# A change to a kernel

A Trainium2 kernel in raw Bass. Each change is traced through the code before it is run; then its result is given, and at the end why.

## The inputs

From the reference program:

~~~python
D_MODEL = 1024
BATCH = 1
SEQ = 128
DEPTH = 2
DEC_BATCH = 1
DEC_SEQ = 128
PAST_LEN = 128
GRID_W = 64
N_EVEN = (DEPTH + 1) // 2
N_ODD = DEPTH // 2
A_WIDTH = D_MODEL // 2
A_HEAD = 64
A_HEADS = A_WIDTH // A_HEAD
DECAY_LORA = 64
ICLR_LORA = 64
GATE_LORA = 128
GN_EPS = 64e-5
B_WIDTH = D_MODEL - A_WIDTH
CONV_W = 31
A_COLS = 3 * A_WIDTH + 2 * DECAY_LORA + 2 * ICLR_LORA + GATE_LORA
A_SPLITS = (A_WIDTH, 2 * A_WIDTH, 3 * A_WIDTH, 3 * A_WIDTH + 2 * DECAY_LORA,
            3 * A_WIDTH + 2 * DECAY_LORA + 2 * ICLR_LORA)
EVEN_IN = A_COLS + 2 * B_WIDTH
C_HEAD = 64
C_HEADS = D_MODEL // (2 * C_HEAD)
C_INNER = C_HEADS * 2 * C_HEAD
ROPE_BASE = 10000.0
RMS_EPS = 1e-5
N_GROUPS = 4
EXPERTS_PER_GROUP = 8
N_EXPERTS = N_GROUPS * EXPERTS_PER_GROUP
TOP_K_INNER = 2
EXPERT_FF = 256
LN_EPS = 1e-5
DEEPNORM_ALPHA = (2 * DEPTH) ** 0.25
DEEPNORM_BETA = (8 * DEPTH) ** -0.25
F32 = jnp.float32
kernel_name = 'hybrid_rwkv7_conformer_diffattn_hmoe_dit_step'
~~~

The reference program's inputs, by name, type and shape:

~~~text
x_prompt: float32 [1, 128, 1024]
x_sample: float32 [1, 128, 1024]
state_wkv: float32 [1, 1, 2, 8, 64, 64]
cache_k: float32 [1, 1, 128, 8, 128]
cache_v: float32 [1, 1, 128, 8, 128]
c: float32 [1, 1024]
c_ctx: float32 [1024]
mod_w: float32 [2, 1024, 6144]
mod_b: float32 [2, 6144]
ln1_g: float32 [2, 1024]
ln1_b: float32 [2, 1024]
ln2_g: float32 [2, 1024]
ln2_b: float32 [2, 1024]
ev_in_w: float32 [1, 1024, 2944]
ev_pw_b: float32 [1, 1024]
ev_ts_mu: float32 [1, 1920]
ev_w0: float32 [1, 2, 512]
ev_w_up: float32 [1, 2, 64, 512]
ev_a0: float32 [1, 2, 512]
ev_a_up: float32 [1, 2, 64, 512]
ev_g_up: float32 [1, 128, 512]
ev_k_k: float32 [1, 512]
ev_k_a: float32 [1, 512]
ev_r_k: float32 [1, 8, 64]
ev_gn_g: float32 [1, 512]
ev_gn_b: float32 [1, 512]
ev_dw_w: float32 [1, 31, 512]
ev_dw_b: float32 [1, 512]
ev_cln_g: float32 [1, 512]
ev_cln_b: float32 [1, 512]
ev_out_w: float32 [1, 1024, 1024]
od_in_w: float32 [1, 1024, 3072]
od_lq1: float32 [1, 64]
od_lk1: float32 [1, 64]
od_lq2: float32 [1, 64]
od_lk2: float32 [1, 64]
od_subln_g: float32 [1, 128]
od_out_w: float32 [1, 1024, 1024]
rg_w: float32 [2, 1024, 4]
rg_b: float32 [2, 4]
re_w: float32 [2, 1024, 32]
re_b: float32 [2, 32]
ffn_w_gate: float32 [2, 32, 1024, 256]
ffn_w_up: float32 [2, 32, 1024, 256]
ffn_w_down: float32 [2, 32, 256, 1024]
~~~

## The kernel

This version passes the check below. Parts that the changes do not touch are left out, as marked.

~~~python
from contextlib import ExitStack
import numpy as np
import concourse.bass as bass
from concourse import mybir
F32 = mybir.dt.float32
I32 = mybir.dt.int32
ALU = mybir.AluOpType
ACT = mybir.ActivationFunctionType
AX = mybir.AxisListType.X
P = 128
D = 1024
KT = D // P
T = 128
NS = 2
H = 8
HD = 64
# ... lines 17 to 20 left out
GN_EPS = 64e-5
# ... lines 22 to 25 left out
NE = NG * EPG
FF = 256
# ... lines 28 to 74 left out
class Banks:
    def __init__(self, ps, banks, filled, drained):
        self.ps, self.banks, self.filled, self.drained = ps, banks, filled, drained
        self.no, self.by, self.nth, self.order = {}, {}, {}, []
        self.count = {e: 0 for e in drained}
        self.seen = {}
    def add(self, key, by):
        assert key not in self.no, key
        self.no[key] = len(self.order)
        self.order.append(key)
        self.by[key] = by
        self.count[by] += 1
        self.nth[key] = self.count[by]
    def bank(self, key):
        return self.ps[:, self.banks[self.no[key] % len(self.banks)], :]
    def wait_free(self, pe, key):
        n = self.no[key] - len(self.banks)
        if n >= 0:
            old = self.order[n]
            pe.wait_ge(self.drained[self.by[old]], self.nth[old])
    def wait_filled(self, eng, key):
        eng.wait_ge(self.filled, self.no[key] + 1)
    def drained_by(self, ins, key):
        by = self.by[key]
        self.seen[by] = self.seen.get(by, 0) + 1
        assert self.seen[by] == self.nth[key], key
        ins.then_inc(self.drained[by], 1)
    def wait_drained(self, eng, key):
        eng.wait_ge(self.drained[self.by[key]], self.nth[key])
def copy3(eng, BK, key, hT, s, k0):
# ... lines 105 to 107 left out
    if BK.by[key] == "act":
        BK.drained_by(eng.activation(dst, src, ACT.Copy), key)
    else:
        BK.drained_by(eng.tensor_copy(dst, src), key)
class Steps:
    def __init__(self, eng, sem):
        self.eng, self.sem, self.n = eng, sem, 0
    def inc(self, ins):
        self.n += 1
        ins.then_inc(self.sem, 1)
        return self.n
    def wait(self, n=None):
        self.eng.wait_ge(self.sem, self.n if n is None else n)
    def link(self, ins):
        self.inc(ins)
        self.wait()
# ... lines 124 to 127 left out
def build(nc, a, o):
    ctx = ExitStack()
    sems = {}
    def S(name):
        if name not in sems:
            sems[name] = ctx.enter_context(nc.semaphore(name))
        return sems[name]
    arena = ctx.enter_context(nc.sbuf_tensor("arena", [P, ARENA], F32))
    meta = ctx.enter_context(nc.sbuf_tensor("meta", [1, 1, M_ALL], I32))
    ps = ctx.enter_context(nc.psum_tensor("ps", [P, 8, 512], F32))
    top = [0]
    def region(n):
        at = top[0]
        top[0] += n
        assert top[0] <= ARENA, top[0]
        return at
    def view(at, n, pattern=None, **sizes):
        v = arena[:, at:at + n]
# ... lines 146 to 150 left out
    hT = view(region(KT * 256), KT * 256, "p (k n) -> p k n", k=KT)
# ... lines 152 to 160 left out
    cond = view(region(KT * 32), KT * 32, "p (k n) -> p k n", k=KT)
    small = view(region(320), 320)
# ... lines 163 to 167 left out
    def sv(at, n, pattern=None, **sizes):
        assert at + n <= SCR, (at + n, SCR)
        return view(scr + at, n, pattern, **sizes)
    ident = cst[:, C_ID:C_ID + P]
    SU, SL = cst[:, C_SU:C_SU + P], cst[:, C_SL:C_SL + P]
    UI, LI = cst[:, C_UI:C_UI + P], cst[:, C_LI:C_LI + P]
    blk = cst[:, C_BLK:C_BLK + P]
    iota = cst[:, C_IOTA:C_IOTA + P]
# ... lines 176 to 182 stand in the diff
    for c in range(4):
        chunk(("mod", 0, c), a["mod_w"][0, c], 512, ("mod", 0, c))
    for c in range(6):
        n = min(4, 23 - 4 * c) * P
        last = 4 * c + n // P - 1
        key = ("pa", last) if last < NPA else ("pb", (last - NPA - 1) // 2 if (last - NPA) % 2 else (last - NPA) // 2)
        src = a["ev_in_w"][:, c * 4096:c * 4096 + 8 * n]
        chunk(("evin", c), src, n, key)
    for c in range(4, 12):
        chunk(("mod", 0, c), a["mod_w"][0, c], 512, ("mod", 0, c))
    for c in range(4):
        chunk(("mod", 1, c), a["mod_w"][1, c], 512, ("mod", 1, c))
    for c in range(4, 12):
        chunk(("mod", 1, c), a["mod_w"][1, c], 512, ("mod", 1, c))
    for c in range(2):
        chunk(("out", 0, c), a["ev_out_w"][c], 512, ("mix", 0, 1, c))
# ... lines 199 to 201 left out
    for c in range(2):
        chunk(("out", 1, c), a["od_out_w"][c], 512, ("mix", 1, 1, c))
    at_chunk = {name: i for i, (name, *_) in enumerate(chunks)}
    ring_ld = [S(f"ring_loaded{i}") for i in range(3)]
    ASIDE = {("mod", 0, 3): 8192, ("evin", 0): 0, ("evin", 1): 4096}
    in_ring = [i for i, (name, *_) in enumerate(chunks) if name not in ASIDE]
    turn = {i: r for r, i in enumerate(in_ring)}
    def slot(name):
        i = at_chunk[name]
        cols = chunks[i][2]
        v = sv(PRE + ASIDE[name], 4096) if name in ASIDE else ring[:, turn[i] % 3, :]
        return v[:, 0:8 * cols].rearrange("p (k n) -> p k n", k=KT)
    def wait_chunk(pe, name):
        if name in ASIDE:
            pe.wait_ge(S("loaded_" + "_".join(map(str, name))), 16)
        else:
            r = turn[at_chunk[name]]
            pe.wait_ge(ring_ld[r % 3], 16 * (r // 3 + 1))
# ... lines 220 to 228 left out
    def plan_mod(l, c):
        BK.add(("mod", l, c), "dve")
    def plan_fold(l, c):
        if c // 2 in (2, 5):
            BK.add(("gate", l, c), "act")
# ... lines 234 to 241 left out
        for h2 in range(2):
# ... lines 243 to 247 left out
    for key in PROJECTION:
# ... lines 249 to 252 left out
    LAG = 5
    rest = [(0, c) for c in range(4, 12)] + [(1, c) for c in range(12)]
    SPAN = LAG * (len(UNITS) - 1) + len(STEPS)
    beside0 = {k: [] for k in range(SPAN)}
    for k, lc in zip(list(range(5)) + list(range(6, 36, 2)), rest):
        beside0[k].append(("mod",) + lc)
        beside0[k + 1].insert(0, ("fold",) + lc)
    for k, z in ((3, 0), (10, 1)):
        beside0[k].append(("fin", z))
    for k, z in ((5, 0), (16, 1)):
# ... lines 263 to 278 stand in the diff
        [("new", 0), ("old", ("turn", 5)), "fill", ("old", 5)],
        [("new", ("turn", 1)), "fill", ("new", 1), ("old", 6)],
# ... lines 281 to 287 stand in the diff
            elif kind[0] == "new" and new < len(UNITS):
                WKV += [(part, new) if part in STEPS else ("turn", new, part[1]) for part in kind[1:]]
            elif kind[0] == "old" and old >= 0:
                WKV += [(part, old) if part in STEPS else ("turn", old, part[1]) for part in kind[1:]]
            WKV.append(("conv", 2 if kind == "fill" else 1))
        WKV += [key for key in beside0[k] if key not in fill]
    WKV[WKV.index(("gram", 0)) + 1:WKV.index(("gram", 0)) + 1] = [("start",), ("bonus",)]
    for key in WKV:
        kind = key[0]
# ... lines 297 to 304 left out
        elif kind in range(LEVELS):
# ... lines 306 to 316 left out
        elif kind == "mod":
            plan_mod(*key[1:])
        elif kind == "fold":
            plan_fold(*key[1:])
        elif kind in ("fT", "st"):
            BK.add(key, "act")
# ... lines 323 to 334 stand in the diff
    def plan_moe(l):
        for s in range(NS):
            for h2 in range(2):
                BK.add(("xT", f"e{l}", s, h2), "act" if s == 0 or h2 == 0 else "dve")
# ... lines 339 to 346 left out
        for h2 in range(2):
# ... lines 348 to 352 left out
    for h2 in range(2):
# ... lines 354 to 360 left out
    def attention_order():
        for n in range(len(PAIRS1) + 1):
            if n == 8:
                yield "mix", 1, 0, 0
# ... lines 365 to 377 left out
    for key in ATT:
# ... lines 379 to 406 left out
    gnp = sv(PA_at + 1792, 1024, "p (g n) -> p g n", g=2)
    fint = view(gbc_at + 1024, 1024, "p (t c n) -> p t c n", t=AT, c=2)
    finq = sv(PA_at + 2816, 1024, "p (g t c n) -> p g t c n", g=2, t=AT, c=2)
    OB = sv(12032, 1024, "p (s n) -> p s n", s=NS)
    VT = sv(13056, 1024, "p (s n) -> p s n", s=NS)
# ... lines 412 to 417 left out
    LX = sv(PRE + 4096, 3072, "p (q b i n) -> p q b i n", q=2, b=2, i=4)
# ... lines 419 to 424 left out
    yb, tb = view(gbc_at + 1024, 512), view(gbc_at + 1536, 512)
# ... lines 426 to 429 left out
    bon = small[:, 32:48]
    fsc = small[:, 48:64].rearrange("p (z t s) -> p z t s", z=2, t=AT)
    st8 = small[:, 64:112]
    bns = small[:, 112:144]
    lns = small[:, 144:160]
    zl = sv(0, 2048, "p (s n) -> p s n", s=NS)
# ... lines 436 to 457 left out
    def ev(at, n, pattern=None, **sizes):
# ... lines 459 to 487 left out
    def _(sp):
# ... lines 489 to 505 left out
        for i in range(6, FIRST_OF_1 + 1):
            if i == 8:
                BK.wait_filled(sp, ("mod", 0, 3))
                sp.dma_start(S0, a["s0t"]).then_inc(S("ld_s0"), 16)
            load_chunk(sp, i)
        for l in range(2):
            BK.wait_filled(sp, ("mix", l, 1, 1))
            sp.dma_start(rw, a["r_w"][l].rearrange("p (k n) -> p k n", k=KT)).then_inc(S("ld_rw"), 16)
# ... lines 514 to 554 left out
    def _(pool):
# ... lines 556 to 564 left out
        own = Steps(pool, S("pool_steps"))
# ... lines 566 to 570 left out
        own.wait()
# ... lines 572 to 576 left out
        pool.dma_start(gnp, a["ev_gn"].partition_broadcast(P)).then_inc(S("ld_gn"), 16)
        states = 0
        for n, (l, c) in enumerate(MOD_ORDER[7:], 7):
            bias_load(n)
            while states < 4 and BK.no[("st", states)] < BK.no[("mod", l, c)]:
                z, q = states // 2, states % 2
                BK.wait_drained(pool, ("st", states))
                pool.dma_start(o["state"][z, 4 * q:4 * q + 4].rearrange("h v k -> v h k"),
                               STS[0:HD, states % 2, :].rearrange("v (h k) -> v h k", h=4))\
# ... lines 586 to 595 left out
        for l in range(2):
            for part in (2, 5):
                q = 32 * gate_slot(l, part)
                BK.wait_drained(pool, ("gate", l, 2 * part + 1))
                pool.dma_start(gates_hbm[gate_slot(l, part)], gaterow[q:q + NS, :]).then_inc(S("gates_kept"), 16)
        def gate_load(l, w, s):
            pool.dma_start(gbc[:, s, :], gates_hbm[gate_slot(l, 2 if w == 0 else 5), s].partition_broadcast(P))\
                .then_inc(S(f"ld_gbc{s}"), 16)
        BK.wait_filled(pool, ("cT", 1))
        pool.wait_ge(S("conv_read"), 1)
# ... lines 606 to 612 stand in the diff
            BK.wait_drained(pool, ("mix", l, 1, 1))
            for s in range(NS):
                gate_load(l, 1, s)
            pool.dma_start(rb, a["r_b"][l].partition_broadcast(P)).then_inc(S("ld_rb"), 16)
            ln_load(l, 1)
# ... lines 618 to 631 left out
    def _(pe):
        def mod(l, c):
            key = ("mod", l, c)
            wait_chunk(pe, key)
            BK.wait_free(pe, key)
            w, bank = slot(key), BK.bank(key)
            for k in range(KT):
# ... lines 639 to 642 left out
        def fold(l, c):
            part, half = c // 2, c % 2
            pick = cst[:, C_SEL:C_SEL + 2 * P:P]
            if part in (2, 5):
                key = ("gate", l, c)
                BK.wait_free(pe, key)
                BK.wait_drained(pe, ("mod", l, c))
# ... lines 650 to 652 left out
            elif half:
                key = ("modT", l, part)
                BK.wait_free(pe, key)
                BK.wait_drained(pe, ("mod", l, c))
                for k in range(KT):
# ... lines 658 to 673 left out
        def project_out(l, s, n):
            if n == 0:
                for h2 in range(2):
                    BK.wait_drained(pe, ("oT", l, s, h2))
            key = ("mix", l, s, n)
            if s == 0:
                wait_chunk(pe, ("out", l, n))
            BK.wait_free(pe, key)
            for k in range(KT):
                mm = pe.matmul(BK.bank(key), hT[:, k, s * T:(s + 1) * T], slot(("out", l, n))[:, k, :],
# ... lines 684 to 692 stand in the diff
            mod(0, c)
            fold(0, c)
        pe.wait_ge(S("ld_x"), 32)
        x_transposes("m0")
        wait_hT("m0")
        for key in PROJECTION:
# ... lines 699 to 708 left out
            if kind == "V":
                transposes(key, [V_[:, t, key[1] * T:(key[1] + 1) * T] for t in range(AT)])
# ... lines 711 to 713 left out
            if kind in ("pa", "pb"):
                tiles = [key[1]] if kind == "pa" else [NPA + 2 * key[1], NPA + 2 * key[1] + 1]
                for n, i in enumerate(tiles):
                    wait_chunk(pe, ("evin", i // 4))
                    for k in range(KT):
                        mm = pe.matmul(bank[:, n * 256:n * 256 + 256],
                                       slot(("evin", i // 4))[:, k, (i % 4) * P:(i % 4 + 1) * P],
                                       hT[:, k, :], start=(k == 0), stop=(k == KT - 1))
            elif kind == "w":
                _, s, z = key
                mm = pe.matmul(bank, PA[64 * z:64 * z + 64, 0, s * T:(s + 1) * T], wup[64 * z:64 * z + 64, :],
# ... lines 725 to 793 left out
        def wkv_level(u, j):
# ... lines 795 to 821 left out
            else:
# ... lines 823 to 825 left out
                for i in range(4):
                    mm = pe.matmul(BK.bank(key)[:, i * HD:(i + 1) * HD], lt[i], now[:, i, P:P + HD], start=True, stop=True)
                mm.then_inc(filled, 1)
        def wkv_start(u, half):
            s, z, q = UNITS[u]
            for i in (half, half + 2):
                b, t, h = 64 * half, 2 * q + i // 2, 4 * q + i
                mm = pe.matmul(ps[:, 6 + s, h * HD:(h + 1) * HD], OPS[b:b + 64, z, t, s, 1, :], S0[b:b + 64, z, t, :],
                               start=False, stop=False, skip_group_check=True)
# ... lines 835 to 840 stand in the diff
                          start=(z == 0 and h == 0), stop=False, skip_group_check=True)
            if s == 1:
                pe.wait_ge(S("y_done"), u)
                wkv_start(u, 0).then_inc(S("y_even"), 1)
        def wkv_out(u):
# ... lines 846 to 850 left out
            for i in range(4):
                h = 4 * q + i
                mm = pe.matmul(ps[:, 6 + s, h * HD:(h + 1) * HD], MAT[:, q, i, 1, :], LX[:, q, LEVELS % 2, i, P:P + HD],
                               start=False, stop=(z == 1), skip_group_check=True)
            mm.then_inc(S("y_done"), 1)
        def wkv_final(z, half):
# ... lines 857 to 859 left out
            for t in range(AT):
                for c in range(2):
                    mm = pe.transpose(BK.bank(key)[:, (2 * t + c) * HD:(2 * t + c + 1) * HD],
                                      fint[b:b + 64, t, c, :], ident[b:b + 64, b:b + 64])
            mm.then_inc(filled, 1)
        def wkv_state(u):
            s, z, q = UNITS[u]
            key = ("st", u)
            BK.wait_free(pe, key)
            BK.wait_drained(pe, ("fT", z, 1))
            for i in range(4):
                fin = finq[:, i % 2, 2 * q + i // 2]
                h, dst = 4 * q + i, BK.bank(key)[0:HD, i * HD:(i + 1) * HD]
                pe.matmul(dst, LX[:, q, LEVELS % 2, i, P:P + HD], fin[:, 0, :], start=True, stop=False)
                mm = pe.matmul(dst, VT[:, s, h * HD:(h + 1) * HD], fin[:, 1, :], start=False, stop=True)
            mm.then_inc(filled, 1)
        def wkv_gate(s):
            key = ("g", s)
            BK.wait_free(pe, key)
            pe.wait_ge(S("lora"), 2)
            pe.matmul(BK.bank(key), PA[:, 2, s * T:(s + 1) * T], gup, start=True, stop=True).then_inc(filled, 1)
        for key in WKV:
# ... lines 882 to 896 left out
            elif kind == "mod":
                mod(*key[1:])
            elif kind == "fold":
                fold(*key[1:])
            elif kind == "fT":
                wkv_final(*key[1:])
            elif kind == "st":
                wkv_state(key[1])
            elif kind == "cln" and key[2] == 0:
                pe.wait_ge(S("conv"), CONV_W * AT)
                transposes(("cT", key[1]), [CONV[:, t, key[1] * T:(key[1] + 1) * T] for t in range(AT)])
            elif kind == "g":
# ... lines 909 to 917 stand in the diff
        def moe(l):
            for s in range(NS):
                pe.wait_ge(S("x_new"), norm_no(l, 0, s) + 1)
                for h2 in range(2):
# ... lines 922 to 927 left out
                for k in range(KT):
                    mm = pe.matmul(BK.bank(key)[:, 0:36], hT[:, k, s * T:(s + 1) * T], rw[:, k, :],
                                   start=(k == 0), stop=(k == KT - 1))
                mm.then_inc(filled, 1)
                for h2 in range(2):
                    transposes(("hb", l, s, h2), [hT[:, 4 * h2 + n, s * T:(s + 1) * T] for n in range(4)])
# ... lines 934 to 971 left out
            def scatter(n, last=False):
                pe.wait_ge(S(f"y_read{l}"), n + 2)
# ... lines 974 to 983 left out
            with pe.Fori(0, steps) as n:
# ... lines 985 to 994 left out
                pe.wait_ge(S(f"y_read{l}"), n + 1)
# ... lines 996 to 1041 left out
        for h2 in range(2):
# ... lines 1043 to 1072 left out
        def values(n):
# ... lines 1074 to 1077 left out
            for m in range(4):
                hh = 2 * hp + m
                for i in range(s + 1):
                    own_v = QKV[:, s, 2 * D + hh * P:2 * D + (hh + 1) * P]
                    vals = CV[:, hh * P:(hh + 1) * P] if (s, i) == (1, 0) else own_v
                    at = (m % 2) * (s + 1) + i
# ... lines 1084 to 1095 left out
        for key in ATT:
# ... lines 1097 to 1106 left out
        BK.wait_drained(pe, ("oT", 1, 1, 0))
# ... lines 1108 to 1110 left out
        BK.wait_drained(pe, ("oT", 1, 1, 1))
# ... lines 1112 to 1115 left out
    def _(act):
        A = nc.scalar.activation
        own = Steps(act, S("act_steps"))
        def take(key):
            BK.wait_filled(act, key)
            return BK.bank(key)
        def copy(key, out, n=512):
            BK.drained_by(A(out, take(key)[:, 0:n], ACT.Copy), key)
        def modulated(key, s, k0, l, part):
# ... lines 1125 to 1130 left out
            BK.drained_by(ins, key)
        def rsqrt(out, src, ready, n, done):
            act.wait_ge(S(ready), n)
            own.link(A(out, src, ACT.Ln))
            A(out, out, ACT.Exp, scale=-0.5).then_inc(S(done), 1)
        def gate_row(l, c):
            part, half = c // 2, c % 2
            if part in (2, 5):
                key, q = ("gate", l, c), 32 * gate_slot(l, part)
                BK.drained_by(A(gaterow[q:q + 2, half * 512:half * 512 + 512], take(key)[q:q + 2, :], ACT.Copy), key)
# ... lines 1141 to 1147 left out
        def projected(i):
# ... lines 1149 to 1154 left out
            BK.drained_by(A(PA[:, i, :], bank[:, 0:256], ACT.Copy, scale=nvec[:, TILES[i]:TILES[i] + 1]), key)
# ... lines 1156 to 1178 left out
        def learning_rate(z, tp):
# ... lines 1180 to 1184 left out
            BK.drained_by(ins, ("a", z, tp))
        def decays(z, t):
# ... lines 1187 to 1194 left out
            BK.drained_by(ins, ("cum", z, t))
# ... lines 1196 to 1228 left out
        for s in range(NS):
            copy(("V", s), VT[:, s, :])
# ... lines 1231 to 1233 left out
        def wkv_rhs(u):
            for half in range(2):
                key = ("rhs", u, half)
                src = take(key)[:, 0:2 * HD].rearrange("p (i n) -> p i n", i=2)
                BK.drained_by(A(LX[:, UNITS[u][2], 0, half::2, P:P + HD], src, ACT.Copy), key)
        def wkv_state(u):
            key, q = ("st", u), UNITS[u][2]
            bank = take(key)
# ... lines 1242 to 1247 stand in the diff
                wkv_rhs(key[1])
            elif kind == LEVELS - 2:
                wkv_turned(key[1], LEVELS - 1)
            elif kind == "turn":
                wkv_turned(*key[1:])
            elif kind == "fold":
# ... lines 1254 to 1256 left out
            elif kind == "st":
                wkv_state(key[1])
            elif kind == "cln" and key[2] == 1:
                c = key[1]
                rsqrt(st8[:, 32 + c:33 + c], st8[:, 34 + c:35 + c], "cln_var", c + 1, "cln_rstd")
            elif kind == "cln" and key[2] == 3:
# ... lines 1263 to 1273 stand in the diff
        copy3(act, BK, ("oT", 0, 1, 0), hT, 1, 0)
        def moe(l):
            norm_rsqrt(l, 0, 0)
            for h2 in range(2):
# ... lines 1278 to 1290 left out
            act.sem_inc(S(f"y_read{l}"), 1)
            def gathered(n):
                act.wait_ge(S(f"gathered{l}"), n * 2 + 1)
                A(xg[:, 0:4, :].rearrange("p k n -> p (k n)"), ps[:, 4, :], ACT.Copy).then_inc(S(f"xg_act{l}"), 1)
            gathered(0)
            with act.Fori(0, steps) as n:
                act.wait_ge(S(f"gu1_done{l}"), n + 2)
                A(hid[:, 0, :], ps[:, 6, 0:256], ACT.Exp, scale=-1.0).then_inc(S(f"gate_exp{l}"), 1)
                gathered(n + 1)
                act.wait_ge(S(f"turned{l}"), n + 1)
                A(tH, ps[:, 7, 0:256], ACT.Copy).then_inc(S(f"tH{l}"), 1)
                act.wait_ge(S(f"scattered{l}"), n + 1)
                A(tG, ps[:, 7, 256:512], ACT.Copy).then_inc(S(f"tG{l}"), 1)
                act.wait_ge(S(f"down{l}"), n * 2 + 3)
                A(ysb[:, 0:512], ps[:, 4, :], ACT.Copy).then_inc(S(f"y_read{l}"), 1)
# ... lines 1306 to 1319 left out
        def keys_out(key, dst):
            BK.drained_by(A(dst, take(key).rearrange("p (h n) -> p h n", h=4), ACT.Copy), key)
        for h2 in range(2):
# ... lines 1323 to 1329 left out
        def exps(n):
            s, hp = PAIRS1[n]
            nk = T * (s + 1)
            for z in range(2):
# ... lines 1334 to 1343 left out
                BK.drained_by(ins, ("sc", s, hp, z))
        exps(0)
        for n in range(len(PAIRS1) + 1):
            if n >= 1:
# ... lines 1348 to 1352 left out
                BK.drained_by(A(ATb[:, b, 0:w], take(("aT", s, hp))[:, 0:w], ACT.Copy), ("aT", s, hp))
# ... lines 1354 to 1364 left out
    def _(dve):
        V = nc.vector
        TT, TS, STT = V.tensor_tensor, V.tensor_scalar, V.scalar_tensor_tensor
        own = Steps(dve, S("dve_steps"))
        mods = [0]
        def take(key):
            BK.wait_filled(dve, key)
            return BK.bank(key)
        def sig(ins, name):
            ins.then_inc(S(name), 1)
        def mod(l, c):
# ... lines 1376 to 1378 left out
            bank = take(("mod", l, c))
# ... lines 1380 to 1384 left out
            BK.drained_by(TT(dst, bank, bias_at(n), ALU.add), ("mod", l, c))
        def fold(l, c):
            part = c // 2
            if c % 2 and part not in (2, 5):
                key = ("modT", l, part)
                src = take(key)[:, 0:16]
                dst = modT[:, l, part].rearrange("p k s -> p (k s)")
                BK.drained_by(TS(dst, src, 1.0 if part in (1, 4) else 0.0, None, ALU.add), key)
        def modulated(key, s, k0, l, part):
            bank = take(key)
            BK.wait_drained(dve, ("modT", l, part + 1))
            for n in range(4):
                k = k0 + n
                ins = TS(hT[:, k, s * T:(s + 1) * T], bank[:, n * P:(n + 1) * P], modT[:, l, part + 1, k, s:s + 1],
                         modT[:, l, part, k, s:s + 1], ALU.mult, ALU.add)
            BK.drained_by(ins, key)
        def gated_half(l, w, s, z, half, src):
# ... lines 1402 to 1408 stand in the diff
                own.inc(ins)
            else:
                sig(ins, "sums_read")
                dve.wait_ge(S("sums_read"), l * NS + s + 1)
                own.wait()
        def layer_norm(l, w, s, z, src=None):
            n = norm_no(l, w, s)
            for half in range(2 if src else 0):
                gated_half(l, w, s, z, half, src(half))
            own.link(STT(z[:, s, :], x[:, s, :], ALPHA, z[:, s, :], ALU.mult, ALU.add))
            for half in range(2):
                own.inc(V.bn_stats(bns[:, half * 6:half * 6 + 6], z[:, s, half * 512:(half + 1) * 512]))
            own.wait()
            own.link(V.bn_aggr(lns[:, 0:2], bns[:, 0:12].rearrange("p (n c) -> p n c", c=6)))
            sig(TS(lns[:, 4 + s:5 + s], lns[:, 1:2], LN_EPS, None, ALU.add), "ln_var")
            dve.wait_ge(S("ld_ln"), 16 * (l * 2 + w + 1))
            own.link(STT(z[:, s, :], z[:, s, :], lns[:, 0:1], lnp[:, 0, :], ALU.subtract, ALU.mult))
            dve.wait_ge(S("ln_rstd"), n + 1)
            sig(STT(x[:, s, :], z[:, s, :], lns[:, 8 + s:9 + s], lnp[:, 1, :], ALU.mult, ALU.add), "x_new")
# ... lines 1428 to 1435 left out
        pairs = lambda at: condw[:, at:at + 16].rearrange("p (k s) -> p k s", s=NS)
        sig(TT(cond[:, :, 0:NS], pairs(32), pairs(16), ALU.mult), "cond")
        for c in range(2):
            mod(0, c)
            fold(0, c)
# ... lines 1441 to 1473 left out
        def gate_one(t):
            dve.wait_ge(S("eg"), t + 1)
            sig(TS(eg[:, t, :], eg[:, t, :], EXP_MAX, 1.0, ALU.min, ALU.add), "eg_one")
        def gated(t):
# ... lines 1478 to 1482 left out
            BK.drained_by(ins, ("pb", t))
        def add_w0(s, z):
            BK.drained_by(TT(lw[:, s, z, :], take(("w", s, z)), w0b[:, z, :], ALU.add), ("w", s, z))
# ... lines 1486 to 1500 left out
        def keys(z):
# ... lines 1502 to 1505 left out
            own.wait()
# ... lines 1507 to 1522 left out
        for tp in range(2):
            bank = take(("ss", tp))
            if tp == 0:
                BK.wait_filled(dve, ("ss", 1))
            BK.drained_by(TS(sq[:, tp * 512:(tp + 1) * 512], bank, 1e-24, None, ALU.max), ("ss", tp))
# ... lines 1528 to 1533 left out
        gate_one(0)
# ... lines 1535 to 1538 left out
        gate_one(1)
        centres(1)
        gated(1)
        def operands(z):
            BK.wait_drained(dve, ("cum", z, 3))
            for s in range(NS):
                f, at0 = (1, 0) if (z == 0) == (s == 1) else (0, 128)
                own.inc(V.tensor_copy(fsc[:, z, :, s], FG[:, f, z, :, s, at0]))
            BK.wait_filled(dve, ("cum", 1, 3))
            up, dn = ((0, slice(1, 129)), (1, slice(1, 129))) if z == 0 else ((1, slice(0, 128)), (0, slice(0, 128)))
            pre = (0, slice(0, 128)) if z == 0 else (1, slice(1, 129))
            for c, (src, (f, r)) in enumerate([(KK, pre), (R_, up), (Ab[:, z], dn), (KZ[:, z], dn)]):
                out = OPS[:, z, :, :, c, :].rearrange("p t s n -> p (t s) n")
                sig(TT(out, src.rearrange("p t (s n) -> p (t s) n", s=NS),
# ... lines 1553 to 1561 stand in the diff
            dve.wait_ge(S("ld_s0"), 16)
            for z in range(2):
                for t in range(AT):
                    ins = TS(S0[:, z, t, :], S0[:, z, t, :], fsc[:, z, t, 1:2], None, ALU.mult)
                    if (z, t) != (1, 3):
                        own.inc(ins)
            sig(ins, "s0")
        def take_bonus():
            BK.drained_by(V.tensor_copy(bon, take(("bonus",))[:, 0:16]), ("bonus",))
            BK.wait_drained(dve, ("bonus",))
        taps = [0]
        def conv(n):
            for _ in range(n):
# ... lines 1575 to 1577 left out
                src, w = glu[:, t, :, j:j + T], vec[:, V_DW + j * AT + t:V_DW + j * AT + t + 1]
                out = CONV[:, t, :].rearrange("p (s n) -> p s n", s=NS)
                if j == 0:
                    ins = TS(out, src, w, vec[:, V_DB + t:V_DB + t + 1], ALU.mult, ALU.add)
                else:
                    dve.wait_ge(S("conv"), taps[0] - AT + 1)
                    ins = STT(out, src, w, out, ALU.mult, ALU.add)
                sig(ins, "conv")
# ... lines 1586 to 1619 stand in the diff
            own.link(V.bn_aggr(st8[:, 36 + 2 * s:38 + 2 * s], bns[:, 12:18].rearrange("p (n c) -> p n c", c=6)))
            sig(TS(st8[:, 34 + s:35 + s], st8[:, 37 + 2 * s:38 + 2 * s], LN_EPS, None, ALU.add), "cln_var")
            BK.drained_by(V.tensor_copy(OB[:, s, :], bank), ("cT", s))
            if s == 1:
                own.wait()
                sig(V.memset(small[:, 240:242], 0.0), "conv_read")
        def cln_norm(s):
            y = OB[:, s, :]
            dve.wait_ge(S("ld_cln"), 16)
            BK.wait_drained(dve, ("cT", s))
            own.link(STT(y, y, st8[:, 36 + 2 * s:37 + 2 * s], cln[:, 0, :], ALU.subtract, ALU.mult))
            dve.wait_ge(S("cln_rstd"), s + 1)
            own.link(STT(y, y, st8[:, 32 + s:33 + s], cln[:, 1, :], ALU.mult, ALU.add))
            sig(TS(sigb[s], y, -80.0, None, ALU.max), "cln_y")
        def cln_silu(s):
# ... lines 1635 to 1637 left out
            sig(TT(OB[:, s, :], OB[:, s, :], sigb[s], ALU.mult), "mixed_b")
            dve.wait_ge(S("mixed_b"), s + 1)
        def wkv_gram(u):
            s, z, q = UNITS[u]
            m = cst[:, C_SU:C_SU + 512].rearrange("p (c n) -> p c n", c=4)[:, z::2, :]
            m = m.rearrange("p (o c) n -> p o c n", o=1).broadcast_to([P, 2, 2, P])
            for i in range(4):
                key = ("gram", u, i)
                BK.drained_by(TT(MAT[:, q, i].rearrange("p (b c) n -> p b c n", b=2),
                                 take(key).rearrange("p (b c n) -> p b c n", b=2, c=2), m, ALU.mult), key)
            m = (SL if z == 0 else SU).rearrange("p (o n) -> p o n", o=1).broadcast_to([P, 2, P])
            for half in range(2):
                key = ("L", u, half)
                BK.drained_by(TT(LX[:, q, 0, half::2, 0:P], take(key)[:, 0:256].rearrange("p (i n) -> p i n", i=2), m,
                                 ALU.mult), key)
        def wkv_level(u, j):
            q = UNITS[u][2]
            now, new = LX[:, q, j % 2], LX[:, q, (j + 1) % 2]
# ... lines 1656 to 1659 left out
            if j < LEVELS - 2:
                for a2 in range(2):
                    key = ("LX", u, j, a2)
                    src = take(key)[:, 0:384].rearrange("p (i n) -> p i n", i=2)
                    pair = slice(2 * a2, 2 * a2 + 2)
                    own.inc(V.tensor_copy(new[:, pair, 0:P], src[:, :, 0:P]))
                    BK.drained_by(TT(new[:, pair, P:P + HD], src[:, :, P:P + HD], now[:, pair, P:P + HD], ALU.add), key)
            else:
                key = ("X", u, j)
                BK.drained_by(TT(new[:, :, P:P + HD], take(key)[:, 0:256].rearrange("p (i n) -> p i n", i=4),
                                 now[:, :, P:P + HD], ALU.add), key)
        def finals(z):
            if z == 1:
                BK.wait_filled(dve, ("fT", 0, 1))
            for t in range(AT):
                for c in range(2):
                    ins = TS(fint[:, t, c, :], OPS[:, z, t, 0, 2 + c, :], fsc[:, z, t, 0:1], None, ALU.mult)
                    if (t, c) != (AT - 1, 1):
                        own.inc(ins)
            sig(ins, "fin")
        for key in WKV:
# ... lines 1681 to 1690 left out
                conv(key[1])
            elif kind == "mod":
                mod(*key[1:])
            elif kind == "fold":
# ... lines 1695 to 1700 stand in the diff
                cln_stats(key[1])
            elif kind == "cln" and key[2] == 2:
                cln_norm(key[1])
            elif kind == "cln" and key[2] == 4:
# ... lines 1705 to 1714 stand in the diff
            rv = lambda at, n, pattern=None, **z: (rt_[:, at:at + n].rearrange(pattern, **z) if pattern else rt_[:, at:at + n])
            lg = rv(R_LG, 72, "p (s n) -> p s n", s=NS)
            dve.wait_ge(S("ld_rb"), 16 * (l + 1))
            for s in range(NS):
                if s == 1:
                    modulated(("xT", f"e{l}", 1, 1), 1, 4, l, 3)
                BK.drained_by(TT(lg[:, s, :], take(("lg", l, s))[:, 0:36], rb, ALU.add), ("lg", l, s))
            BK.wait_drained(dve, ("lg", l, 1))
            sc = rt_[:, R_S:R_S + 64]
            two = lambda at: sc[:, at:at + 2]
            bc2 = lambda at, n: two(at).rearrange("p (s o) -> p s o", o=1).broadcast_to([P, NS, n])
            row = lambda at, n: cst[:, at:at + n].rearrange("p (o n) -> p o n", o=1).broadcast_to([P, NS, n])
            def first_max(v, n, best, onehot, at_iota):
                own.link(V.tensor_reduce(two(best), v, AX, ALU.max))
                own.link(TT(onehot, v, bc2(best, n), ALU.is_equal))
                own.link(STT(onehot, onehot, -1000.0, row(at_iota, n), ALU.mult, ALU.add))
                own.link(V.tensor_reduce(two(30), onehot, AX, ALU.min))
# ... lines 1732 to 1736 left out
            sig(TT(ex, lg[:, :, 0:4], bc2(0, 4), ALU.subtract), "routed1")
            t4 = rv(R_T4, 64)
            for s in range(NS):
                own.inc(TT(t4[:, s * 32:(s + 1) * 32].rearrange("p (g e) -> p g e", g=NG),
                           lg[:, s, 4:36].rearrange("p (g e) -> p g e", g=NG),
                           ohg[:, s, :].rearrange("p (g o) -> p g o", o=1).broadcast_to([P, NG, EPG]), ALU.mult))
            own.wait()
            ein = rv(R_EIN, 16, "p (s n) -> p s n", s=NS)
            for s in range(NS):
                own.inc(V.tensor_reduce(ein[:, s, :], t4[:, s * 32:(s + 1) * 32].rearrange("p (g e) -> p e g", g=NG), AX, ALU.add))
            own.wait()
# ... lines 1748 to 1758 left out
            own.wait()
# ... lines 1760 to 1775 left out
            BK.drained_by(V.tensor_copy(slot_of, bank[:, 0:64]), ("pos", l))
# ... lines 1777 to 1796 left out
            BK.drained_by(ins, ("base", l))
# ... lines 1798 to 1803 left out
            BK.drained_by(V.tensor_copy(meta[0:1, 0, M_LOAD:M_LOAD + NC * MAXS], rt_[0:1, R_KV:R_KV + NC * MAXS]), ("eid", l))
# ... lines 1805 to 1810 left out
            at, chunk, col = sc[:, 42:46], sc[:, 6:10], sc[:, 10:14]
# ... lines 1812 to 1845 left out
            def gathered(n):
                dve.wait_ge(S(f"gathered{l}"), n * 2 + 2)
                V.tensor_copy(xg[:, 4:8, :].rearrange("p k n -> p (k n)"), ps[:, 5, :]).then_inc(S(f"xg_dve{l}"), 1)
# ... lines 1849 to 1854 left out
            with dve.Fori(0, steps) as n:
# ... lines 1856 to 1860 left out
                TT(hid[:, 0, :], hid[:, 0, :], ps[:, 6, 0:256], ALU.mult).then_inc(S(f"dve_hid{l}"), 1)
                dve.wait_ge(S(f"dve_hid{l}"), n * 3 + 3)
                TT(hid[:, 1, :], hid[:, 0, :], ps[:, 6, 256:512], ALU.mult).then_inc(S(f"hid{l}"), 1)
# ... lines 1864 to 1868 left out
                V.tensor_copy(ysb[:, 512:1024], ps[:, 5, :]).then_inc(S(f"y_read_dve{l}"), 1)
# ... lines 1870 to 1888 left out
        for q in range(2):
# ... lines 1890 to 1898 left out
            own.wait()
# ... lines 1900 to 1916 left out
        def maxima(n):
# ... lines 1918 to 1924 left out
            for z in range(2):
                own.wait(own.n - 1 + z)
# ... lines 1927 to 1938 left out
        def take_values(n):
            s, hp = PAIRS1[n]
            key = ("pv", s, hp // 2)
            by = inv[:, n:n + 2, 0:2].rearrange("p n (c o) -> p n c o", o=1).broadcast_to([P, 2, 2, P])
            four = lambda v: v.rearrange("p (n c d) -> p n c d", n=2, c=2)
            BK.drained_by(TT(four(OO[:, s, (hp // 2) * 512:(hp // 2 + 1) * 512]), four(take(key)), by, ALU.mult), key)
# ... lines 1945 to 1967 left out
def kernel(**inputs):
# ... lines 1969 to 1972 left out
    cut = lambda w: np.stack([tile(w[:, c:c + 512]) for c in range(0, w.shape[1], 512)]).reshape(-1, P, 4096)
# ... lines 1974 to 1982 left out
    gate = a["ffn_w_gate"].reshape(2, NE, KT, P, FF)
    up = a["ffn_w_up"].reshape(2, NE, KT, P, FF)
    down = a["ffn_w_down"].reshape(2, NE, 2, P, D)
    exp = np.concatenate([
# ... lines 1987 to 2007 left out
    ins = {k[3:]: nc.dram_tensor(k, v.shape, F32, kind="ExternalInput").ap() for k, v in arrays.items()}
# ... lines 2009 to 2014 left out
~~~

## The check

Each version is built for the chip and then run in the instruction-level simulator with its race detector on. The run must end, and the outputs must be finite and agree with the reference within bounds. A version can fail by a data race, a semaphore race, a deadlock, NaN or inf, wrong values, a read of memory that it has not written, or a refusal by the build. The simulator fills memory that was never written with NaN and refuses most reads of bytes that still belong to an earlier tile.

## Change 1, to the kernel above

~~~diff
--- before.py
+++ after.py
@@ -176,7 +176,7 @@
     ones = cst[:, C_ONE:C_ONE + P]
     filled = S("filled")
     BK = Banks(ps, [0, 1, 2, 3, 4, 5], filled, {"act": S("drained_act"), "dve": S("drained_dve"),
-                                              "exp": S("drained_exp")})
+                                              "exp": S("drained_exp"), "gate": S("drained_gate")})
     chunks = []
     def chunk(name, src, cols, last):
         chunks.append((name, src, cols, last))
@@ -263,16 +263,20 @@
         beside0[k] += [("fT", z, half) for half in range(2)]
     for u in range(4):
         beside0[LAG * u + 10].append(("st", u))
-    beside0[30].append(("g", 0))
-    for part in range(6):
-        beside0[25 + part].append(("gn", 0, part))
+    for s in range(NS):
+        beside0[17 + 19 * s].append(("g", s))
+        beside0[18 + 20 * s].append(("gnp", s))
+    for (s, q), k in {(0, 0): 20, (0, 1): 25, (1, 0): 40}.items():
+        for part in range(3):
+            beside0[k + part].append(("gn", s, q, part))
     beside0[32].append(("oT", 0, 0, 0))
     for c in range(2):
         for part in range(5):
             beside0[32 + c + part].append(("cln", c, part))
     beside0[38] += [("oT", 0, 0, 1), ("oT", 0, 1, 1)]
-    for n in range(2):
-        beside0[41 + 2 * n].append(("mix", 0, 0, n))
+    for i in range(4):
+        beside0[40 + i].append(("piece", i))
+    beside0[44].append(("mix", 0, 0, 1))
     ORDER = [
         [("new", "gram"), ("old", ("turn", 3)), "fill", ("old", 3)],
         ["fill", ("old", ("turn", 4)), ("new", "rhs"), ("old", 4)],
@@ -281,7 +285,7 @@
         [("new", ("turn", 2)), "fill", ("new", 2), ("old", "out")]]
     WKV = []
     for k in range(SPAN):
-        old, new, fill = k // LAG - 1, k // LAG, [key for key in beside0[k] if key[0] in ("mod", "fold")]
+        old, new, fill = k // LAG - 1, k // LAG, [key for key in beside0[k] if key[0] in ("mod", "fold", "piece")]
         for kind in ORDER[k % LAG]:
             if kind == "fill":
                 WKV += fill
@@ -323,12 +327,11 @@
         elif kind == "bonus":
             BK.add(key, "dve")
         elif kind in ("g", "mix"):
-            BK.add(key, "dve")
+            BK.add(key, "gate" if kind == "g" else "dve")
         elif kind == "oT":
             BK.add(key, "act" if key[-1] == 0 else "dve")
         elif kind == "cln" and key[2] == 0:
             BK.add(("cT", key[1]), "dve")
-    BK.add(("g", 1), "dve")
     BK.add(("oT", 0, 1, 0), "act")
     for n in range(2):
         BK.add(("mix", 0, 1, n), "dve")
@@ -606,7 +609,7 @@
         pool.wait_ge(S("gates_kept"), 64)
         gate_load(0, 0, 0)
         ln_load(0, 0)
-        pool.wait_ge(S("mixed_a"), 2)
+        pool.wait_ge(S("mixed_a"), 4)
         pool.wait_ge(S("mixed_b"), 2)
         gate_load(0, 0, 1)
         for l in range(2):
@@ -684,9 +687,19 @@
                                start=(k == 0), stop=(k == KT - 1))
             mm.then_inc(filled, 1)
         def out_tiles_0(s, h2):
-            pe.wait_ge(S("mixed_a" if h2 == 0 else "mixed_b"), s + 1)
+            pe.wait_ge(S("mixed_a" if h2 == 0 else "mixed_b"), 2 * s + 2 if h2 == 0 else s + 1)
             src = VT if h2 == 0 else OB
             transposes(("oT", 0, s, h2), [src[:, s, t * P:(t + 1) * P] for t in range(AT)])
+        def first_piece(i):
+            if i == 0:
+                pe.wait_ge(S("y_read"), 2)
+                wait_chunk(pe, ("out", 0, 0))
+                for h2 in range(2):
+                    BK.wait_drained(pe, ("oT", 0, 0, h2))
+            for k in (2 * i, 2 * i + 1):
+                mm = pe.matmul(ps[:, 6, :], hT[:, k, 0:T], slot(("out", 0, 0))[:, k, :], start=(k == 0), stop=(k == KT - 1))
+            if i == 3:
+                mm.then_inc(S("mix00"), 1)
         pe.wait_ge(S("cond"), 1)
         pe.wait_ge(S("ld_cst"), 16)
         for c in range(4):
@@ -835,6 +848,8 @@
             return mm
         def wkv_known(u):
             s, z, q = UNITS[u]
+            if (z, q) == (1, 1):
+                pe.wait_ge(S("y_read"), 2 * s + 1)
             for i in range(4):
                 h = 4 * q + i
                 pe.matmul(ps[:, 6 + s, h * HD:(h + 1) * HD], MAT[:, q, i, 3, :], VT[:, s, h * HD:(h + 1) * HD],
@@ -909,9 +924,10 @@
                 wkv_gate(key[1])
             elif kind == "oT":
                 out_tiles_0(*key[2:])
+            elif kind == "piece":
+                first_piece(key[1])
             elif kind == "mix":
                 project_out(*key[1:])
-        wkv_gate(1)
         out_tiles_0(1, 0)
         for n in range(2):
             project_out(0, 1, n)
@@ -1242,6 +1258,8 @@
             if u >= 2:
                 act.wait_ge(S("state_out"), 32)
             BK.drained_by(A(STS[0:HD, q, :], bank[0:HD, 0:256], ACT.Copy), key)
+        def head_rsqrt(s, q):
+            rsqrt(st8[:, 16 + 4 * q:20 + 4 * q], st8[:, 8 + 4 * q:12 + 4 * q], "gn_var", 2 * s + q + 1, "gn_rstd")
         for key in WKV:
             kind = key[0]
             if kind == "rhs":
@@ -1263,11 +1281,11 @@
                 c = key[1]
                 act.wait_ge(S("cln_y"), c + 1)
                 A(sigb[c], sigb[c], ACT.Exp, scale=-1.0).then_inc(S("cln_exp"), 1)
-            elif kind == "gn" and key[2] == 2:
-                rsqrt(st8[:, 16:24], st8[:, 8:16], "gn_var", key[1] + 1, "gn_rstd")
+            elif kind == "gn" and key[3] == 1:
+                head_rsqrt(*key[1:3])
             elif kind == "oT" and key[-1] == 0:
                 copy3(act, BK, key, hT, 0, 0)
-        rsqrt(st8[:, 16:24], st8[:, 8:16], "gn_var", 2, "gn_rstd")
+        head_rsqrt(1, 1)
         def norm_rsqrt(l, w, s):
             n = norm_no(l, w, s)
             rsqrt(lns[:, 8 + s:9 + s], lns[:, 4 + s:5 + s], "ln_var", n + 1, "ln_rstd")
@@ -1402,7 +1420,9 @@
             if half == 0:
                 dve.wait_ge(S(f"ld_gbc{s}"), 16 * (2 * l + w + 1))
             ins = TT(z[:, s, half * 512:(half + 1) * 512], gbc[:, s, half * 512:(half + 1) * 512], src, ALU.mult)
-            if w == 0:
+            if (l, w, s, half) == (0, 0, 0, 0):
+                own.link(ins)
+            elif w == 0:
                 BK.drained_by(ins, ("mix", l, s, half))
                 BK.wait_drained(dve, ("mix", l, s, half))
             elif half == 0:
@@ -1553,9 +1573,9 @@
                        FG[:, f, z, :, :, r].rearrange("p t s n -> p (t s) n"), ALU.mult), "ops")
         operands(0)
         gate_one(2)
-        gate_one(3)
         gated(2)
         operands(1)
+        gate_one(3)
         gated(3)
         dve.wait_ge(S("ops"), 8)
         def start_states():
@@ -1586,34 +1606,39 @@
                 taps[0] += 1
         heads = lambda v: v.rearrange("p (h n) -> p h n", h=H)
         each = lambda v: v.rearrange("p (h o) -> p h o", o=1).broadcast_to([P, H, HD])
-        def group_norm(s, part):
-            y3 = heads(ps[:, 6 + s, :])
+        scaled = [OB, gnp]
+        def norm_weights(s):
+            to, bank = scaled[s], take(("g", s))
+            own.link(TT(heads(tb), heads(VT[:, s, :]), each(bon[:, s * 8:s * 8 + 8]), ALU.mult))
+            dve.wait_ge(S("ld_gn"), 16)
+            own.link(TT(tb, tb, gnp[:, 1, :], ALU.add))
+            own.link(TT(to[:, 0, :], gnp[:, 0, :], bank, ALU.mult))
+            BK.drained_by(TT(to[:, 1, :], tb, bank, ALU.mult), ("g", s))
+            BK.wait_drained(dve, ("g", s))
+        def group_norm(s, q, part):
+            at = slice(256 * q, 256 * q + 256)
+            four = lambda v: v.rearrange("p (h n) -> p h n", h=4)
+            by = lambda c: st8[:, c + 4 * q:c + 4 * q + 4].rearrange("p (h o) -> p h o", o=1).broadcast_to([P, 4, HD])
+            eight = lambda c: st8[:, c + 4 * q:c + 4 * q + 4]
+            y, t, bank = yb[:, at], tb[:, at], ps[:, 6 + s, at]
             if part == 0:
-                dve.wait_ge(S("y_done"), 4 * s + 4)
+                dve.wait_ge(S("y_done"), 4 * s + 3 + q)
                 BK.wait_filled(dve, ("fT", 1, 1))
-                own.link(V.tensor_reduce(st8[:, 0:8], y3, AX, ALU.add))
-                own.link(TS(st8[:, 0:8], st8[:, 0:8], 1.0 / HD, None, ALU.mult))
-                own.inc(TT(heads(yb), y3, each(st8[:, 0:8]), ALU.subtract))
+                own.link(V.tensor_reduce(eight(0), four(bank), AX, ALU.add))
+                own.link(TS(eight(0), eight(0), 1.0 / HD, None, ALU.mult))
+                sig(TT(four(y), four(bank), by(0), ALU.subtract), "y_read")
             elif part == 1:
-                own.wait()
-                own.link(TT(tb, yb, yb, ALU.mult))
-                own.link(V.tensor_reduce(st8[:, 24:32], heads(tb), AX, ALU.add))
-                sig(TS(st8[:, 8:16], st8[:, 24:32], 1.0 / HD, GN_EPS, ALU.mult, ALU.add), "gn_var")
-            elif part == 2:
-                own.link(TT(heads(tb), heads(VT[:, s, :]), each(bon[:, s * 8:s * 8 + 8]), ALU.mult))
-            elif part == 3:
-                dve.wait_ge(S("gn_rstd"), s + 1)
-                own.link(TT(heads(yb), heads(yb), each(st8[:, 16:24]), ALU.mult))
-                dve.wait_ge(S("ld_gn"), 16)
-                own.link(TT(yb, yb, gnp[:, 0, :], ALU.mult))
-            elif part == 4:
-                own.link(TT(yb, yb, gnp[:, 1, :], ALU.add))
-                own.link(TT(yb, yb, tb, ALU.add))
+                dve.wait_ge(S("y_read"), 2 * s + q + 1)
+                own.link(TT(t, y, y, ALU.mult))
+                own.link(V.tensor_reduce(eight(24), four(t), AX, ALU.add))
+                sig(TS(eight(8), eight(24), 1.0 / HD, GN_EPS, ALU.mult, ALU.add), "gn_var")
             else:
-                bank = take(("g", s))
-                BK.drained_by(TT(VT[:, s, :], yb, bank, ALU.mult), ("g", s))
-                BK.wait_drained(dve, ("g", s))
-                sig(V.memset(small[:, 242:244], 0.0), "mixed_a")
+                dve.wait_ge(S("gn_rstd"), 2 * s + q + 1)
+                if s == 0:
+                    BK.wait_filled(dve, ("st", 2 + q))
+                own.link(TT(four(y), four(y), by(16), ALU.mult))
+                own.link(TT(y, y, scaled[s][:, 0, at], ALU.mult))
+                sig(TT(VT[:, s, at], y, scaled[s][:, 1, at], ALU.add), "mixed_a")
         def cln_stats(s):
             bank = take(("cT", s))
             own.link(V.bn_stats(bns[:, 12:18], bank))
@@ -1695,6 +1720,8 @@
                 fold(*key[1:])
             elif kind == "fin":
                 finals(key[1])
+            elif kind == "gnp":
+                norm_weights(key[1])
             elif kind == "gn":
                 group_norm(*key[1:])
             elif kind == "cln" and key[2] == 0:
@@ -1705,10 +1732,12 @@
                 cln_silu(key[1])
             elif kind == "oT" and key[-1] == 1:
                 copy3(dve, BK, key, hT, key[2], 4)
-            elif kind == "mix":
-                gated_half(0, 0, 0, zl, key[3], take(key))
-        for part in range(6):
-            group_norm(1, part)
+        group_norm(1, 1, 0)
+        group_norm(1, 1, 1)
+        dve.wait_ge(S("mix00"), 1)
+        gated_half(0, 0, 0, zl, 0, ps[:, 6, :])
+        group_norm(1, 1, 2)
+        gated_half(0, 0, 0, zl, 1, take(("mix", 0, 0, 1)))
         layer_norm(0, 0, 0, zl)
         layer_norm(0, 0, 1, zl, lambda half: take(("mix", 0, 1, half)))
         def moe(l):
~~~

### Trace

1. Hunks, in order.
- `BK` gains a drain counter `"gate"` on semaphore `drained_gate`; banks stay `[0..5]`.
- `beside0`: `g` at k=17 and 36, `gnp` at 18 and 38, `gn` in half-bank parts at 20-22, 25-27 and 40-42, `piece` at 40-43, `("mix",0,0,1)` at 44.
- `fill` also takes `piece`.
- `g` is counted on `gate`; the trailing `("g",1)` add goes.
- Pool waits `mixed_a` for 4.
- PE: `out_tiles_0` waits 2s+2, `first_piece` accumulates in bank 6 and raises `mix00`, `wkv_known` waits `y_read`, and the tail `wkv_gate(1)` goes.
- ACT: `head_rsqrt` handles four heads at a time.
- DVE: `gated_half` has a link case; `gate_one(3)` moves; `norm_weights` writes OB or gnp; `group_norm` works per half of banks 6/7; the tail is reordered.

2. Clock of the schedule. `ORDER[k % LAG]` has five rows, with new unit k//5 and old unit k//5-1. The steps are gram, rhs, 0..6 and out, so `SPAN` is 35+10 = 45 and k runs 0..44. Key 44 exists. Unit u's out falls at k = 5u+9: unit 2 at 19, unit 3 at 24, unit 6 at 39, unit 7 at 44.

3. Half-bank reads. `gn(0,0,0)` at k=20 waits `y_done` 3, reached by out(2) at 19. `gn(0,1,0)` at 25 waits 4, out(3) at 24. `gn(1,0,0)` at 40 waits 7, out(6) at 39. The tail waits 8. Counts agree.

4. Can PE write bank 6 or 7 while DVE reads its first half? `wkv_known` for (1,1) waits `y_read` 2s+1, that is 1 or 3, before the first matmul there. `wkv_known(7)` waits `y_done` 7, so it comes no earlier than k=40. Which step calls it is left out, so whether its wait for the end-of-row `gn` at 40 could block that row cannot be settled from the printed lines.

5. Bank 6 as accumulator. `first_piece(0)` waits `y_read` 2 (both halves of bank 6 read), the chunk, and the drains of both `oT` keys, placed at 32 and 38. The group starts at k==0 and ends at k==7, then `mix00` reaches 1; DVE waits for that. `own.link` completes the DVE read, and only later does `x_new` let the expert code use bank 6. Ordered.

6. tb against fint. tb is `gbc_at+1536`, inside fint. `norm_weights(0)` writes tb at k=18 while PE transposes fint for `fT(1,*)` at 16; the old wait on `("fT",1,1)` comes only in `group_norm`. `take(("g",0))` executes first, and `filled` must reach the number of a key added after fT, so those transposes are complete.

7. Semaphore totals. `mixed_a` gets one per (s, q): 2 after k=27, 4 at the end. `out_tiles_0(0,0)` wants 2 and `out_tiles_0(1,0)` wants 4. `gn_var` and `gn_rstd` use 2s+q+1, values 1..4 in that order on both engines. The `dve` drain order keeps `("mix",0,0,1)` ahead of `("mix",0,1,*)`.

8. How long does a `g` key hold its bank? `wait_free` makes PE wait, for key number N+6, until key N is drained. `g` is drained only by `norm_weights`:
`BK.drained_by(TT(to[:, 1, :], tb, bank, ALU.mult), ("g", s))`.
That call stands at the end of its row, because `WKV += [key for key in beside0[k] if key not in fill]` comes after all of the row's unit steps.

9. First trip, s=0. `g` ends row 17 and `gnp` ends row 18. Row 18 is `[new turn 1, fill, new 1, old 6]`. Its keys: two `LX`, one `X`, one `mod` and the turn, which fits one bank if it is the four 128-column transposes (its add line is left out). That is 5 keys, so PE reaches N+5 without needing `g`'s bank. This one passes by a single bank.

10. Second trip, s=1. `17 + 19 * s` is 36 and `18 + 20 * s` is 38, so two rows lie between.
Row 37 (37%5 = 2, new 7, old 6) is `[("new", 0), ("old", ("turn", 5)), "fill", ("old", 5)]`. Row 38 is `[("new", ("turn", 1)), "fill", ("new", 1), ("old", 6)]`.
Counting only keys visible in DVE's `wkv_level`: `LX(7,0,0)`, `LX(7,0,1)`, `X(6,5)`, `LX(7,1,0)`, `LX(7,1,1)`, `X(6,6)`. That makes six even with no turn key. The turned blocks that ACT copies (`wkv_turned` for 5, 6 and 1) add about three more, pulling the sixth key forward to around turn 1 of unit 7.

11. What happens at N+6? With N the number of `("g",1)`, `wait_free` looks up `order[N]` = `("g",1)`, counted on `gate` with nth 2, so PE waits `drained_gate` >= 2. It stands at 1 from `("g",0)`.
DVE must do `norm_weights(1)` to raise it. In its own loop over `WKV`, that comes after `wkv_level(7,1)` and `wkv_level(6,6)` in row 38. The last of these takes `("X", 6, 6)`, needing `filled` at that key's number or beyond. `filled` is raised by PE in key order, and PE is stopped at or before that key.
PE therefore waits for DVE's drain and DVE waits for PE's fill.

12. Could anything else free the bank? `drained_gate` is raised only in `drained_by` for `g` keys, and the only printed drain of them is in `norm_weights`. The new counter separates drain order from `dve` but leaves the rotation of six banks unchanged. In the earlier version `("g",0)` and its `gn` part 5 both stood at the end of row 30, and `("g",1)` came after the loop, so no level key lay between fill and drain. The hidden PE lines of `wkv_level` must free each bank before writing it, as its keys rotate through the same `Banks`; skipping that would be a race instead.

13. Remaining places. The operands of `norm_weights` are legal: one PSUM input per instruction, and gnp is rewritten in place at `[:,0]` and `[:,1]` only after the linked read of `gnp[:,1]`. s=0 has used gnp earlier and writes OB. Moving `gate_one(3)` keeps it ahead of `gated(3)`.

14. Weighing. The cycle at rows 37-38 does not depend on timing: the fixed orders on PE and DVE meet it every time, and it rests on at least six visible keys between `("g",1)` and its drain with six banks. No race found above precedes it. The forecast is a deadlock between PE at `wait_free` on `drained_gate` and DVE at a level of unit 7 or 6.

Verdict before the run: it deadlocks (chance of passing: 6 in 100).

### Result

The version deadlocked.

~~~text
DeadlockException: Deadlock detected!
simulate(): machine quiescent with 44 timeline(s) still parked — deadlock:
  core 0 I-112: parked on SemWait { wait: SyncWait { sync_type: semaphore, id: 100, ant_name: Some("filled"), wait_mode: sem_ge_imm, wait_value: Some(200), wait_reg: None }, receive_overhead_ns: 0 }
  core 0 I-2106: parked on SemWait { wait: SyncWait { sync_type: semaphore, id: 104, ant_name: Some("drained_gate"), wait_mode: sem_ge_imm, wait_value: Some(1), wait_reg: None }, receive_overhead_ns: 29 }
  core 0 I-4216: parked on SemWait { wait: SyncWait { sync_type: semaphore, id: 100, ant_name: Some("filled"), wait_mode: sem_ge_imm, wait_value: Some(187), wait_reg: None }, receive_overhead_ns: 8 }
[cut]
~~~

## Trying a fix

Steps 8 and 11 describe the cycle, but step 9 cleared the trip that fails: the message shows a wait for `drained_gate` at 1, so PE stops on the bank of `("g", 0)`, not of `("g", 1)`. The message is cut and names no engines; the likely reading is I-2106 for PE in `wait_free` and I-4216 for ACT. The lines `beside0[17 + 19 * s].append(("g", s))` and `beside0[18 + 20 * s].append(("gnp", s))` leave row 18 between fill and drain. If a turn takes two keys, row 18 holds two turn keys, one `mod`, two `LX` and `("X", 2, 6)`: the sixth needs the bank of `g`, while DVE takes it before `norm_weights(0)`. ACT then waits for the next key, turn 2 of unit 3. The 200 fits `("mod", 1, 4)` in row 20, thirteen keys later. Both trips need fewer than six keys in between; putting `g` directly before `gnp` leaves none.

~~~diff
--- before.py
+++ after.py
@@ -265,6 +265,5 @@
         beside0[LAG * u + 10].append(("st", u))
     for s in range(NS):
-        beside0[17 + 19 * s].append(("g", s))
-        beside0[18 + 20 * s].append(("gnp", s))
+        beside0[18 + 20 * s] += [("g", s), ("gnp", s)]
     for (s, q), k in {(0, 0): 20, (0, 1): 25, (1, 0): 40}.items():
         for part in range(3):
~~~

With `g` next to `gnp` at the ends of rows 18 and 38, DVE has taken every earlier key before it drains the gate bank, so no later fill stands in its way, and `drained_gate` still counts 1 and 2. `norm_weights` keeps its place, and its wait for the fill still follows `fT`. The risk is a fault the deadlock hid: early use of `OB` or `ld_gn`, or the left-out place where `wkv_known` waits for `y_read`. Chance of passing: 83 in 100.

The patched version passed the check.

The patched version passed, so the wait on `drained_gate` is now met, and the check found no second fault behind it; it was not run on a chip. The patch cures the fault. It gives up only PE's head start: `g` is now filled at the ends of rows 18 and 38, not 17 and 36. That a turn takes two keys, and which engine each wait belongs to, was a guess at left-out or unprinted facts. `OB`, `ld_gn` and `wkv_known` gave no fault.

## Why change 1 failed

The rule is from the code: six banks are reused in key order, and `wait_free` makes PE wait at the sixth key after a key for that key's drain. A drain that DVE makes only after taking that sixth key can never come. Before the change, `("g",0)` and its gn part 5 both stood at the end of row 30, and `("g",1)` came after the loop. The waits are the program's own and cannot be met, so a chip would hang too, as the Trainium skill's page on debugging hangs describes (not run).

The trace in hindsight. The mechanism of steps 8, 11 and 12 decided it, but the place was wrong. Step 9, "This one passes by a single bank", is false: the first trip deadlocks, so at least six keys follow. It took the turn for one key, whose add line is left out. Step 11, "It stands at 1 from `("g",0)`", is false for this run: it stood at 0. Step 14, "The cycle at rows 37-38", is false for this run: row 18 stops it. Step 10's six visible keys (two `LX` and an `X` in each of rows 37 and 38) recount correctly and would also close a cycle, never reached. Its "about three more" is a guess; with two keys to a turn, turns 5, 6 and 1 would add six, and the sixth key would stand in row 37 already, not around turn 1 of unit 7. The patched version shows that step 4's open doubt does not deadlock there.

To carry over. When a key in a rotating bank pool is moved, count all the keys added to the pool after it, whichever engine drains them, up to its drain, for every trip. With six banks, a cycle closes when the draining engine must wait, itself or through another engine, for the fill of the sixth or a later key before it drains the first. A separate drain counter does not help.
